# A change to a kernel

A Trainium2 kernel in raw Bass. Each change is traced through the code before it is run; then its result is given, and at the end why.

## The inputs

From the reference program:

~~~python
D_MODEL = 2048
BATCH = 1
SEQ = 256
DEPTH = 1
ATTN_WIDTH = D_MODEL // 2
ATTN_HEAD_DIM = 128
ATTN_HEADS = ATTN_WIDTH // ATTN_HEAD_DIM
DILATED_BRANCHES = ((128, 1), (512, 4), (2048, 16))
ROPE_THETA = 500000.0
ROPE_DIM = ATTN_HEAD_DIM // 4
HG_WIDTH = D_MODEL - ATTN_WIDTH
HG_EXPAND = 128
HG_HEADS = HG_WIDTH // HG_EXPAND
HG_CHUNK = 64
MIX_WIDTH = ATTN_WIDTH + HG_WIDTH
IN_COLS = 3 * ATTN_WIDTH + 4 * HG_WIDTH
D_FF = 4 * D_MODEL
N_MOD = 6
EPS = 1e-6
N_MIXERS = 3
SB_HEADS = 16
SB_HEAD_DIM = D_MODEL // SB_HEADS
SB_WIDTH = SB_HEADS * SB_HEAD_DIM
Q_BLOCK = 128
GM_CHUNK = 128
GM_GROUPS = 16
GM_WIDTH = D_MODEL
GM_GROUP_DIM = GM_WIDTH // GM_GROUPS
SSD_INNER = 2 * D_MODEL
SSD_HEAD_DIM = 64
SSD_HEADS = SSD_INNER // SSD_HEAD_DIM
SSD_GROUPS = 8
SSD_HPG = SSD_HEADS // SSD_GROUPS
SSD_STATE = 128
SSD_CONV = 4
SSD_CHUNK = 128
SSD_CONV_DIM = SSD_INNER + 2 * SSD_GROUPS * SSD_STATE
SSD_PROJ = SSD_INNER + SSD_CONV_DIM + SSD_HEADS
def setup_inputs(seed=0):
    out = dict(first_inputs(seed))
    for name, value in second_inputs(seed + 1).items():
        if name != "x":
            out[name + "_2"] = value
    return out
def setup_inputs(seed=0):
    import zlib
    import numpy as np
    out = dict(_drawn_inputs(seed))
    spreads = {}
    factors = {'norm1_w': 4.108,
     'q_norm_w': 8.0,
     'k_norm_w': 8.0,
     'attn_out_norm_w': 4.353,
     'hg_lb_logits': 6.899,
     'hg_norm_w': 6.569,
     'norm_mix_g_2': 4.396,
     'norm_mlp_g_2': 3.654,
     'sb_q_norm_g_2': 8.0,
     'sb_k_norm_g_2': 8.0}
    for name, (base, spread) in spreads.items():
        noise = np.random.default_rng([zlib.crc32(name.encode()), seed]).standard_normal(out[name].shape)
        drawn = base * np.exp(spread * noise) if base else spread * noise
        out[name] = __import__('jax').numpy.asarray(drawn.astype(out[name].dtype))
    for name, factor in factors.items():
        out[name] = (out[name] * factor).astype(out[name].dtype)
    return out
~~~

## The kernel

This version passes the check below. Parts that the changes do not touch are left out, as marked.

~~~python
from contextlib import ExitStack
import concourse.bass as bass
import numpy as np
from concourse import mybir
F32 = mybir.dt.float32
F32R = mybir.dt.float32r
I32 = mybir.dt.int32
U8 = mybir.dt.uint8
ALU = mybir.AluOpType
ACT = mybir.ActivationFunctionType
AX_X = mybir.AxisListType.X
P = 128
S, D = 256, 2048
T = S // P
KT = D // P
NC_ = 512
CH = 4
HD = 128
GH = NC_ // HD
AW = D // 2
# ... lines 21 to 23 left out
HALF = HD // 8
THETA = 500000.0
NEG = -1e30
SCALE = float(HD) ** -0.5
HG_GROUPS, AT_GROUPS, SB_GROUPS = HW // NC_, AW // NC_, D // NC_
PROJ0 = 0
OUT0 = PROJ0 + 4 * HG_GROUPS + 3 * AT_GROUPS
MLP0 = OUT0 + D // NC_
# ... lines 32 to 38 left out
SHIFT1, SCALE1, GATE1, SHIFT2, SCALE2, GATE2 = range(6)
ADA_BLOCKS = 4 * D // NC_
OUT_EARLY, WO_EARLY = 9, 9
ADA_EARLY = ADA_BLOCKS - D // NC_
ADA_SLOTS = 4 * ADA_EARLY
OUT_ORDER = WO_ORDER = [(b, k) for b in range(3) for k in (0, 1, 2)] + [(b, 3) for b in range(3)] + [(3, k) for k in range(4)]
HG1_SLOT = CH * (OUT0 - 4)
LEVEL_SLOTS = (range(HG1_SLOT, HG1_SLOT + 12),)
def ada_pieces(slot):
    def before(x):
        return 3 * x // 2 if x <= CH * 3 else 3 * CH * 3 // 2 + 2 * (x - CH * 3) - sum(v < x for r in LEVEL_SLOTS for v in r)
    last = 2 * ADA_SLOTS
    return range(min(before(slot), last), min(before(slot + 1), last))
def ada_collected(slot):
    return [n for q in ada_pieces(slot) if q % KT == KT - 1 for n in (2 * (q // KT), 2 * (q // KT) + 1)]
WIDE, NARROW, TAIL = (6, 7, 4, 5, 2, 3), (6, 7), (2, 3, 7, 4, 5)
MIX_BANKS = ((4, 5), (6, 7), (4, 5), (6, 7))
EARLY4, LATE4 = (0, 1, 2, 3, 4, 5), (6, 7)
ALL = tuple(range(KT // 2))
PIECES_BEFORE = {0: 0, 1: 4, 2: 6}
MIX_JOBS = 2 + HG_GROUPS + 2 * AT_GROUPS
POWER_OF = {0: 1, 1: 2 + 2 * AT_GROUPS, 2: MIX_JOBS + 1, 3: MIX_JOBS + 2, 5: MIX_JOBS + 3 + 2 * SB_GROUPS}
LEVELS = (1, 2, 4, 8, 16)
WIDTHS = (0, 1, 2, 4, 8, 16, 32, 64, 128)
NFINE = 1 + len(LEVELS)
NLV = len(WIDTHS)
def build(nc, a, out):
    ctx = ExitStack()
    with ctx:
        def sb(name, shape, dt=F32, c=ctx):
            return c.enter_context(nc.sbuf_tensor(name, shape, dt))
        def sem(name):
            return ctx.enter_context(nc.semaphore(name))
        X = sb("X", [P, T, D])
        to_line_a = sb("to_line_a", [P, 96])
        A_hi, A_lo = sb("A_hi", [P, KT, S], F32R), sb("A_lo", [P, KT, S], F32R)
# ... lines 75 to 83 left out
        mod = sb("mod", [P, 6, KT])
        g1, g2, gmix, zero_c, one_c = (sb(n, [P, KT]) for n in ("g1", "g2", "gmix", "zero_c", "one_c"))
# ... lines 86 to 89 left out
        ssq, rstd, mhalf = sb("ssq", [P, 8]), sb("rstd", [P, 8]), sb("mhalf", [P, 8])
        ssq_blocks = sb("ssq_blocks", [P, D // NC_, T])
# ... lines 92 to 100 left out
        QN, KN, VN, GN = (sb(n, [P, T, NC_], c=over) for n in ("QN", "KN", "VN", "GN"))
        qT, bT, kT, E0 = (sb(n, [P, GH, S], c=over) for n in ("qT", "bT", "kT", "E0"))
        AM = sb("AM", [P, 3, GH, P], c=over)
        over.close()
        start = ExitStack()
        MS = sb("MS", [P, 2, D], c=start)
# ... lines 107 to 109 left out
        ACC = sb("ACC", [P, T, D])
        RE, SQ = sb("RE", [P, T, NC_]), sb("SQ", [P, T, NC_])
        gate_w = sb("gate_w", [P, 2, D])
        SEL = sb("SEL", [P, 7 * 32])
        ada_ring = X[:, :, :].rearrange("p t (h n) -> p (t h) n", n=2 * NC_)
# ... lines 115 to 118 left out
        PS = ctx.enter_context(nc.psum_tensor("PS", [P, 8, NC_], F32))
        params_in, bcast_in, x_in = sem("params_in"), sem("bcast_in"), sem("x_in")
        sbw_in, w_rdy = sem("sbw_in"), sem("w_rdy")
        raw_in = [sem(f"raw_in{j}") for j in range(CH)]
        hi_rdy, lo_rdy, chunk_done = sem("hi_rdy"), sem("lo_rdy"), sem("chunk_done")
        pool_const, dve_const, act_const, pe_const = (sem(n) for n in ("pool_const", "dve_const", "act_const", "pe_const"))
        ada_in = [sem(f"ada_in{j}") for j in range(CH)]
        ada_used, ada_sum, arg_rdy = sem("ada_used"), sem("ada_sum"), sem("arg_rdy")
        ring_in = [sem(f"ring_in{j}") for j in range(CH)]
        parts_rdy = sem("parts_rdy")
        gate_w_in, gate_w_used = [sem(f"gate_w_in{i}") for i in range(2)], sem("gate_w_used")
        ring_used, sel_rdy, mod_mm, mod_rdy = (sem(n) for n in ("ring_used", "sel_rdy", "mod_mm", "mod_rdy"))
        sum_rdy, rstd_rdy = sem("sum_rdy"), sem("rstd_rdy")
        y_rdy, x_block, row_rdy = sem("y_rdy"), sem("x_block"), sem("row_rdy")
        g_rdy, a_tr, a_hi, a_lo = sem("g_rdy"), sem("a_tr"), sem("a_hi"), sem("a_lo")
        pair_read = [sem(f"pair_read{i}") for i in range(3)]
        gate_diag, gate_mm, gate_rdy = sem("gate_diag"), sem("gate_mm"), sem("gate_rdy")
        relu_rdy, sq_rdy, h_tr, h_hi, h_lo, acc_read = (sem(n) for n in ("relu_rdy", "sq_rdy", "h_tr", "h_hi", "h_lo", "acc_read"))
        q_sig, f_rdy, g_sig, lv_wide = (sem(n) for n in ("q_sig", "f_rdy", "g_sig", "lv_wide"))
        hg_tr, lv_rdy, lv_mm, lv_cp = (sem(n) for n in ("hg_tr", "lv_rdy", "lv_mm", "lv_cp"))
        o_mm, o_sq, o_out = sem("o_mm"), sem("o_sq"), sem("o_out")
# ... lines 140 to 146 stand in the diff
        def mix_part(j):
            return {"steps": (2 * j, 2 * j + 1), "first": 2 * j, "banks": MIX_BANKS[j]}
        def bank(i, lo=0, hi=NC_):
            return PS[:, i, lo:hi]
        def heads_t(tile, i):
            return tile[:, 2 * i:2 * i + 2, :].rearrange("p h s -> p (h s)")
        def split_hi(act, B, j):
            act.wait_ge(raw_in[j], 16 * (B + 1))
            if not isinstance(B, int) or B >= 1:
                act.wait_ge(chunk_done, 4 * (B - 1) + j + 1)
            act.activation(w_hi[:, j, :, :], raw[:, j, :, :], ACT.Copy).then_inc(hi_rdy, 1)
        def split_lo(dve, B, j):
# ... lines 159 to 165 stand in the diff
                    h, l = hi(k, t), lo(k, t)
                    first, last = start and k == 0, stop and k == CH - 1
# ... lines 168 to 181 stand in the diff
            if turned is not None:
                pe.wait_ge(a_lo, KT // 2 * turned + 2 * (j + 1))
            chunk(pe, B, j, pair, lambda k, t: A_hi[:, CH * j + k, P * t:P * t + P],
                  lambda k, t: A_lo[:, CH * j + k, P * t:P * t + P], j == 0, j == CH - 1)
        def turn_pe(pe, n, src, steps=ALL, first=0, banks=WIDE):
            for pos, i in enumerate(steps):
                if n in PIECES_BEFORE and pos % 2 == 0 and n != 1:
                    pe.wait_ge(y_rdy, PIECES_BEFORE[n] + pos // 2 + 1)
                if pos >= len(banks):
                    pe.wait_ge(a_lo, KT // 2 * n + first + pos - len(banks) + 1)
                for q in range(4):
                    kt, t = 2 * i + q // 2, q % 2
                    mm = pe.transpose(bank(banks[pos % len(banks)], P * q, P * q + P), src[:, t, kt * P:kt * P + P], ident[:, :])
                mm.then_inc(a_tr, 1)
        def block_steps(b):
            return {"steps": (2 * b, 2 * b + 1), "first": 2 * b}
        def normalise(act, src, dst, c):
            for t in range(T):
                cols = slice(NC_ * c, NC_ * c + NC_)
                ins = act.activation(dst[:, t, cols], src[:, t, cols], ACT.Copy, scale=rstd[:, t:t + 1])
            ins.then_inc(y_rdy, 1)
        def columns(i, k):
            return slice(S * k, S * k + S), slice(2 * i + k, 2 * i + k + 1)
        def turn_act(act, n, g, s=None, tmp=None, steps=ALL, first=0, banks=WIDE, norm=None, between=None):
            if norm:
                act.wait_ge(rstd_rdy, POWER_OF[n])
                for c in (0, 1):
                    normalise(act, *norm, c)
            for pos, i in enumerate(steps):
                if norm and pos in (2, 4) and 2 * len(steps) == KT:
                    normalise(act, *norm, pos // 2 + 1)
                act.wait_ge(a_tr, KT // 2 * n + first + pos + 1)
                src, hi = bank(banks[pos % len(banks)]), A_hi[:, 2 * i:2 * i + 2, :].rearrange("p k s -> p (k s)")
                if s is not None and pos >= 2:
                    act.wait_ge(a_lo, KT // 2 * n + first + pos - 1)
                for k in range(2):
                    c, kt = columns(i, k)
                    if s is None:
                        ins = act.activation(hi[:, c], src[:, c], ACT.Copy, scale=g[:, kt])
                    else:
                        act.activation(tmp[:, pos % 2, c], src[:, c], ACT.Identity, bias=s[:, kt], scale=g[:, kt])
                if s is not None:
                    act.drain()
                    ins = act.activation(hi, tmp[:, pos % 2, :], ACT.Copy)
                ins.then_inc(a_hi, 1)
                if between and pos in between:
                    between[pos]()
        def turn_dve(dve, n, g, s=None, tmp=None, steps=ALL, first=0, banks=WIDE, between=None):
            dve.drain()
            for pos, i in enumerate(steps):
                dve.wait_ge(a_hi, KT // 2 * n + first + pos + 1)
                src, hi, lo = (bank(banks[pos % len(banks)]), *(x[:, 2 * i:2 * i + 2, :].rearrange("p k s -> p (k s)")
                                                              for x in (A_hi, A_lo)))
                if s is None:
                    for k in range(2):
                        c, kt = columns(i, k)
                        ins = dve.scalar_tensor_tensor(out=lo[:, c], in0=src[:, c], scalar=g[:, kt], in1=hi[:, c].bitcast(F32),
                                                       op0=ALU.mult, op1=ALU.subtract)
                else:
                    ins = dve.tensor_tensor(lo, tmp[:, pos % 2, :], hi.bitcast(F32), ALU.subtract)
                ins.then_inc(a_lo, 1)
                if between and pos in between:
                    between[pos]()
            dve.drain()
# ... lines 246 to 249 left out
        def rsqrt(dve, w, mul, add, meanwhile=None):
            dve.drain()
            dve.tensor_scalar(ssq[:, 0:w], ssq[:, 0:w], mul, add, ALU.mult, ALU.add).then_inc(sum_rdy, 1)
# ... lines 253 to 258 left out
        def _(sp):
# ... lines 260 to 273 left out
            sp.dma_start(X[:, :, :], a["x"].rearrange("a (t p) d -> p (a t) d", p=P)).then_inc(x_in, 16)
# ... lines 275 to 286 left out
            sp.wait_ge(y_rdy, 4)
# ... lines 288 to 298 left out
            def square(B0, w, order, ada):
                v = w.rearrange("a (j k p) (b n) -> p (a j) k b n", j=CH, p=P, n=NC_)
                for pos, (b, k) in enumerate(order):
# ... lines 302 to 306 left out
                    if ada and pos == 2 * CH - 1:
# ... lines 308 to 311 left out
                        sp.dma_start(X[:, :, :], a["x"].rearrange("a (t p) d -> p (a t) d", p=P)).then_inc(x_in, 16)
            def mlp(M, w1, w2, gates):
# ... lines 314 to 322 left out
                def gate_rows(k, half):
                    if not isinstance(k, int):
                        sp.wait_ge(gate_w_used, k - 1)
                    sp.dma_start(gate_w[:, half, :], ada_g[:, k, GATE2, :]).then_inc(gate_w_in[half], 16)
# ... lines 327 to 356 left out
            for b in range(D // NC_):
                cols = slice(NC_ * b, NC_ * b + NC_)
                sp.wait_ge(acc_read, 4 * 2 * NU + 2 * 2 - 3 + b)
                sp.dma_start(out[:, :, cols].rearrange("a (t p) n -> p (a t) n", p=P), X[:, :, cols]).then_inc(stored, 16)
            sp.wait_ge(stored, 16 * D // NC_)
# ... lines 362 to 373 left out
        def _(pool):
            def const(ins):
                ins.then_inc(pool_const, 1)
# ... lines 377 to 383 left out
            for f in range(HALF):
                ins = pool.memset(invf[:, f:f + 1], float(np.float32(THETA ** (-2.0 * f / (2 * HALF)))))
# ... lines 386 to 397 left out
            def power(i):
                pool.wait_ge(sum_rdy, i + 1)
                pool.tensor_tensor(rstd[:, :], ssq[:, :], mhalf[:, :], ALU.pow).then_inc(rstd_rdy, 1)
# ... lines 401 to 403 left out
            for t in range(T):
                pool.memset(ACC[:, t, :], 0.0).then_inc(acc_read, 1)
            for b in range(D // NC_):
                cols = slice(NC_ * b, NC_ * b + NC_)
# ... lines 408 to 412 left out
                pool.tensor_tensor(X[:, :, cols], X[:, :, cols], ACC[:, :, cols], ALU.add).then_inc(x_block, 1)
# ... lines 414 to 416 left out
        def _(act):
# ... lines 418 to 424 left out
            def hg_own(g, B0, s):
                if s == 4:
                    act.wait_ge(chunk_done, 4 * (B0 + 1))
                    act.activation(KN[:, :, :], PS[:, 0:2, :], ACT.Sigmoid).then_inc(q_sig, 1)
                if s == 8:
                    act.wait_ge(chunk_done, 4 * (B0 + 2))
                    act.wait_ge(pair_read[0], AT_GROUPS + 3 * g + 1)
                    act.activation(KN[:, :, :], PS[:, 2:4, :], ACT.Sigmoid).then_inc(pair_read[1], 1)
                if s == 11:
# ... lines 434 to 440 left out
                    c.then_inc(pair_read[1], 1)
                if s == 12:
                    act.wait_ge(chunk_done, 4 * (B0 + 3))
# ... lines 444 to 447 left out
                    act.activation(VN[:, :, :], PS[:, 0:2, :], ACT.Copy).then_inc(pair_read[0], 1)
                if s == 14:
# ... lines 450 to 454 left out
                    for dst, mul, add, done in ((E0, lb1, lb, f_rdy), (kT, lb1_n, lb1, pair_read[0])):
                        for h in range(GH):
                            hh = GH * g + h
                            ins = act.activation(dst[:, h, :], bank(h // 2, S * (h % 2), S * (h % 2) + S), ACT.Identity,
                                                 bias=add[:, hh:hh + 1], scale=mul[:, hh:hh + 1])
                        ins.then_inc(done, 1)
            def wide_copy(g, l):
# ... lines 462 to 464 left out
                if w == P:
                    ins = act.activation(AM[:, 2, :, :].rearrange("p h s -> p (h s)"), bank(b), ACT.Copy)
                else:
                    for r in range(0, P, 2 * w):
                        ins = act.activation(AM[r:r + w, 0:2, :, r + w:r + 2 * w].rearrange("p r h s -> p (r h) s"),
                                             PS[r:r + w, b:b + 2, :].rearrange("p b (h s) -> p (b h) s", s=P)[:, :, r + w:r + 2 * w],
                                             ACT.Copy)
                ins.then_inc(lv_wide, 1)
            def hg_stage(g, B0, s):
                if s - 1 in range(NFINE, NLV):
                    wide_copy(g, s - 1)
                if s == 0:
                    act.wait_ge(chunk_done, 4 * (B0 + 4))
# ... lines 478 to 483 left out
            def from_pair(dst, p, func, by_row):
                if not by_row:
                    return act.activation(dst[:, :, :], PS[:, 2 * p:2 * p + 2, :], func)
                for t in range(T):
                    ins = act.activation(dst[:, t, :], bank(2 * p + t), func, scale=row_r[:, t:t + 1])
                return ins
            def at_own(n, B0, s, by_row=False):
                if s == 4:
# ... lines 492 to 494 left out
                    act.wait_ge(chunk_done, 4 * (B0 + 1))
                    from_pair(QN, 0, ACT.Square, by_row).then_inc(sq_act, 1)
                if s == 8:
                    act.wait_ge(chunk_done, 4 * (B0 + 2))
                    from_pair(KN, 1, ACT.Square, by_row).then_inc(sq_act, 1)
                if s == 10:
# ... lines 501 to 507 left out
                    c.then_inc(pair_read[0], 1)
                if s == 11:
# ... lines 510 to 512 left out
                    c.then_inc(pair_read[1], 1)
            E0f = E0[:, :, :].rearrange("p h s -> p (h s)")
            AMf = AM[:, :, :, :].rearrange("p r h s -> p (r h s)")
            def at_stage(n, B0, s, stick):
                if s == 0:
                    act.wait_ge(chunk_done, 4 * (B0 + 3))
                    if not isinstance(n, int) or n:
                        act.wait_ge(pv_mm, 4 * n)
                    from_pair(VN, 2, ACT.Copy, stick).then_inc(pair_read[2], 1)
# ... lines 522 to 575 left out
            for pos in range(OUT_EARLY):
# ... lines 577 to 580 left out
                if pos in (2, 4):
                    for b in (pos - 2, pos - 1):
                        gate(b, b, (QN, KN)[b // 2][:, b % 2, :])
            turn_act(act, 1, gmix, **mix_part(3))
            for pos in range(OUT_EARLY, CH * 4):
                split_hi(act, OUT0 + 1 + pos // CH, pos % CH)
            def mlp(m, M):
                def relu(B, U, pair):
                    act.wait_ge(chunk_done, 4 * (B + 1))
                    if not isinstance(U, int) or U:
                        act.wait_ge(sq_rdy, U)
                    if m == 0:
                        act.activation(RE[:, :, :], PS[:, pair:pair + 2, :], ACT.Relu).then_inc(relu_rdy, 1)
                    else:
                        for t in range(T):
                            ins = act.activation(RE[:, t, :], bank(pair + t), ACT.Relu, scale=rstd[:, t:t + 1])
                        ins.then_inc(relu_rdy, 1)
# ... lines 598 to 601 left out
                def turn(U, par):
                    act.wait_ge(h_tr, U + 1)
                    act.activation(H_hi[:, par, :, :].rearrange("p k s -> p (k s)"), PS[:, 6:8, :],
                                   ACT.Copy).then_inc(h_hi, 1)
                def down(B, U, par, end=False):
                    for j in range(CH):
                        if not end:
                            split_hi(act, B + 1, j)
                        if j == 1 and par is not None:
                            turn(U + 1, par)
# ... lines 612 to 616 left out
                for j in range(CH):
                    split_hi(act, M + 2, j)
                    if j == 1:
                        turn(NU * m, 0)
                relu(M + 1, NU * m + 1, 0)
                down(M + 2, NU * m, 1)
                with act.Fori(0, NU // 2 - 1) as i:
                    for e in range(2):
# ... lines 625 to 631 stand in the diff
                if b in (1, 2):
                    split_hi(act, QKV0, b - 1)
            for b in (0, 1):
                turn_act(act, 3, colB[:, RB["nmix"][0]:RB["nmix"][0] + KT], banks=(6, 7) if b else (0, 1), **block_steps(b))
            for b in (2, 3):
                split_hi(act, QKV0, b)
                turn_act(act, 3, colB[:, RB["nmix"][0]:RB["nmix"][0] + KT], banks=(6, 7) if b else (0, 1), **block_steps(b))
            def sb_group(g, first):
# ... lines 640 to 649 left out
            turn_act(act, 4, one_c, steps=LATE4, first=len(EARLY4), banks=NARROW)
            for j in range(CH):
                split_hi(act, WO0 + 3, j)
            for b in range(4):
                split_hi(act, MLP1, b)
                turn_act(act, 5, colB[:, RB["nmlp"][0]:RB["nmlp"][0] + KT], banks=NARROW, **block_steps(b))
            mlp(1, MLP1)
        @block.vector
        def _(dve):
            d = dve.drain
            def root(junk):
                for t in range(T):
                    dve.tensor_tensor_reduce(junk[:, t, :], X[:, t, :], X[:, t, :], 1.0, 0.0, ALU.mult, ALU.add,
                                             ssq[:, t:t + 1])
                rsqrt(dve, T, 1.0 / D, EPS)
            rtf = rt[:, :, :].rearrange("p i n -> p (i n)")
            def block_squares(b, ready=0):
                if ready:
                    dve.wait_ge(x_block, ready)
                for t in range(T):
                    xs = X[:, t, NC_ * b:NC_ * (b + 1)]
                    d()
                    dve.tensor_tensor_reduce(rtf, xs, xs, 1.0, 0.0, ALU.mult, ALU.add, ssq_blocks[:, b, t:t + 1])
            def root_of_blocks():
                d()
                dve.tensor_reduce(ssq[:, 0:T], ssq_blocks[:, :, :].rearrange("p b t -> p t b"), AX_X, ALU.add)
# ... lines 676 to 747 left out
            for h in range(2):
                for k in range(KT):
                    sl = ada_raw[:, k % CH, :]
                    dve.wait_ge(ada_in[k % CH], 16 * (h * (KT // CH) + k // CH + 1))
                    if k == 0:
                        ins = dve.tensor_scalar(MS[:, h, :], sl, sc[:, k:k + 1], None, ALU.mult)
                    else:
                        ins = dve.scalar_tensor_tensor(out=MS[:, h, :], in0=sl, scalar=sc[:, k:k + 1],
                                                       in1=MS[:, h, :], op0=ALU.mult, op1=ALU.add)
                    ins.then_inc(ada_used, 1)
                    dve.wait_ge(ada_used, CH + KT * h + k + 1)
            def modulation(sec0, sec1, b=6):
                n = KT * (sec1 - sec0)
                dve.tensor_tensor(mod[:, sec0:sec1, :].rearrange("p s k -> p (s k)"), bank(b, 0, n),
                                  colA[:, KT * sec0:KT * sec1], ALU.add).then_inc(mod_rdy, 1)
            def scale(g_, sec, nm):
                r0 = RA[nm][0]
                d()
                dve.scalar_tensor_tensor(out=g_[:, :], in0=mod[:, sec, :], scalar=1.0, in1=colA[:, r0:r0 + KT],
                                         op0=ALU.add, op1=ALU.mult).then_inc(g_rdy, 1)
# ... lines 768 to 770 left out
            def ada_collect(n, acc):
# ... lines 772 to 774 left out
                ins = dve.tensor_reduce(ada_part[:, n, :], rtf.rearrange("p (b c) -> p b c", c=32), AX_X, ALU.add)
                if n in (D // NC_ - 1, ADA_EARLY - 1, ADA_BLOCKS - 1):
                    ins.then_inc(parts_rdy, 1)
                d()
            def ada_sums(q):
                k, acc = q % KT, ada_acc[:, q // KT % 2, :, :].rearrange("p c n -> p (c n)")
                dve.wait_ge(ring_in[q % CH], 16 * (q // CH + 1))
                if k == 0:
                    ins = dve.tensor_scalar(acc, ada_ring[:, q % CH, :], sc[:, k:k + 1], None, ALU.mult)
                else:
                    dve.wait_ge(ring_used, q)
                    ins = dve.scalar_tensor_tensor(out=acc, in0=ada_ring[:, q % CH, :], scalar=sc[:, k:k + 1],
                                                   in1=acc, op0=ALU.mult, op1=ALU.add)
                ins.then_inc(ring_used, 1)
            def selector(Z):
# ... lines 790 to 793 left out
                for c in (64, 96):
                    d()
                    ins = dve.tensor_tensor(Z[:, 96:128], Z[:, 96:128], ident[:, c:c + 32], ALU.add)
                ins.then_inc(sel_rdy, 1)
# ... lines 798 to 808 left out
            def hg_own(g, B0, s):
                if s == 5:
                    dve.wait_ge(q_sig, g + 1)
                    dve.scalar_tensor_tensor(out=QN[:, :, :], in0=PS[:, 0:2, :], scalar=SCALE, in1=KN[:, :, :],
                                             op0=ALU.mult, op1=ALU.mult).then_inc(pair_read[0], 1)
                if s == 14:
                    dve.wait_ge(f_rdy, g + 1)
                    dve.wait_ge(pair_read[1], AT_GROUPS + 3 * g + 2)
# ... lines 817 to 822 left out
            def grow(w, g, then):
                half = w // 2
                pair = totals(half, g).rearrange("p (n two) -> p n two", two=2)
# ... lines 826 to 829 left out
                dve.tensor_tensor(k_lo, k_lo, pair[:, :, 1:2].to_broadcast([P, n, half]), ALU.mult).then_inc(then, 1)
                if w < P:
                    dve.tensor_tensor(totals(w, g), pair[:, :, 0], pair[:, :, 1], ALU.mult)
            def hg_stage(g, B0, s):
                if s == 1:
                    dve.wait_ge(g_sig, g + 1)
                    dve.tensor_tensor(GN[:, :, :], PS[:, 2:4, :], GN[:, :, :], ALU.mult).then_inc(pair_read[1], 1)
# ... lines 837 to 854 left out
                if s == 11:
# ... lines 856 to 859 left out
                    if g == 0:
                        dve.wait_ge(y_rdy, PIECES_BEFORE[2])
# ... lines 862 to 866 left out
            def head_norm(n, which, tile, b, scale2, rotate, by_row, meanwhile):
# ... lines 868 to 874 left out
                ins = dve.tensor_tensor(wide(tile[:, :, :]), wide(PS[:, b:b + 2, :]),
                                        rstd[:, 0:8].unsqueeze(2).to_broadcast([P, 8, HD]), ALU.mult)
                if rotate:
# ... lines 878 to 887 left out
                    for t in range(T):
# ... lines 889 to 891 left out
                        ins = dve.tensor_tensor(v[:, :, HALF:2 * HALF], r[2], r[3], ALU.add)
                ins.then_inc(n_rdy, 1)
# ... lines 894 to 904 left out
            def at_stage(n, s, stick, col, between=None):
# ... lines 906 to 915 left out
                if s >= 2 and s % 2 == 0 and s <= 2 * GH:
# ... lines 917 to 929 left out
                    else:
# ... lines 931 to 940 left out
                        for t, (c0, c1_) in enumerate(((0, 128), (128, 384))):
                            pp = E0f[:, 384 + c0:384 + c1_]
                            ins = dve.tensor_tensor_reduce(pp, pp, count[:, c0:c1_], 1.0, 0.0, ALU.mult, ALU.add,
                                                           l_[:, t:t + 1])
                        ins.then_inc(p_rdy, 1)
# ... lines 946 to 963 left out
            for i, (kind, idx, B0, nb) in enumerate(groups):
                for s in range(CH * nb):
# ... lines 966 to 981 left out
                    if kind == "hg" and idx == 0:
# ... lines 983 to 991 left out
                        if s == 14:
                            dve.wait_ge(mod_mm, 1)
                            modulation(GATE1, SHIFT2, 4)
            split_lo(dve, OUT0, CH - 1)
            def tail(n, stick, col, turn, g_, steps, banks, B, splits):
                turn_dve(dve, turn, g_, steps=steps, banks=banks)
# ... lines 998 to 1002 left out
            def gate_block(n, b, sec, dst):
                dve.tensor_tensor(dst.rearrange("p (k c) -> p k c", c=P), ident[:, :].unsqueeze(1).to_broadcast([P, 4, P]),
                                  mod[:, sec, 4 * b:4 * b + 4].unsqueeze(2).to_broadcast([P, 4, P]),
                                  ALU.mult).then_inc(gate_diag, 1)
            def out_block(b):
                dve.wait_ge(gate_rdy, b + 1)
                dve.wait_ge(x_in, 32)
                dve.wait_ge(chunk_done, CH * OUT0 + last_of(OUT_ORDER, b))
                p = b % 3
                dve.tensor_tensor(VN[:, :, :], PS[:, 2 * p:2 * p + 2, :],
                                  (QN, KN)[b // 2][:, b % 2, :].unsqueeze(1).to_broadcast([P, T, NC_]),
                                  ALU.mult).then_inc(pair_read[p], 1)
                d()
                xs = X[:, :, NC_ * b:NC_ * (b + 1)]
                dve.tensor_tensor(xs, xs, VN[:, :, :], ALU.add)
                block_squares(b)
                d()
            for pos in range(OUT_EARLY):
                hg_stage(1, OUT0 - 4, pos + 1)
                if pos:
                    split_lo(dve, OUT0 + 1 + (pos - 1) // CH, (pos - 1) % CH)
# ... lines 1024 to 1028 left out
                ada_slot(CH * OUT0 + pos)
            hg_stage(1, OUT0 - 4, 11)
            turn_dve(dve, 1, gmix, **mix_part(3))
            for b in range(3):
                split_lo(dve, OUT0 + 3, b)
                out_block(b)
            split_lo(dve, OUT0 + 3, 3)
            dve.wait_ge(mod_mm, 2)
            modulation(SHIFT2, GATE2)
# ... lines 1038 to 1044 stand in the diff
                    if not isinstance(U, int) or U:
                        dve.wait_ge(h_tr, U)
                    other = RE[:, :, :] if m else PS[:, pair:pair + 2, :]
                    dve.tensor_tensor(SQ[:, :, :], other, RE[:, :, :], ALU.mult).then_inc(sq_rdy, 1)
                def gate_sum(pair, half):
                    d()
                    dve.wait_ge(gate_w_in[half], 16 * (pair + 1))
                    acc = ada_acc[:, :, :, :].rearrange("p a c n -> p (a c n)")
                    c = sc[:, bass.ds(2 * pair + half, 1)]
                    dve.scalar_tensor_tensor(out=acc, in0=gate_w[:, half, :], scalar=c, in1=acc,
                                             op0=ALU.mult, op1=ALU.add).then_inc(gate_w_used, 1)
                def up(B, U, pair=None):
                    for j in range(CH):
                        split_lo(dve, B + 1, j)
                        if pair is not None and j == 1:
                            gate_sum(pair, 0)
                    square(U, 0)
                def turn(U, par):
                    dve.wait_ge(h_hi, U + 1)
                    flat = "p k s -> p (k s)"
                    dve.tensor_tensor(H_lo[:, par, :, :].rearrange(flat), PS[:, 6:8, :],
                                      H_hi[:, par, :, :].rearrange(flat).bitcast(F32), ALU.subtract).then_inc(h_lo, 1)
                def down(B, U, par, pair=None):
                    for j in range(CH):
# ... lines 1069 to 1071 left out
                        dve.tensor_tensor(ac, ac, PS[:, b:b + 2, :], ALU.add).then_inc(acc_read, 1)
                        if j == 1 and par is not None:
                            turn(U + 1, par)
                        if pair is not None and j == 3:
                            gate_sum(pair, 1)
# ... lines 1077 to 1079 left out
                for j in range(CH):
                    split_lo(dve, M + 2, j)
                    if j == 1:
                        turn(NU * m, 0)
# ... lines 1084 to 1088 left out
                    dve.memset(ada_acc[:, :, :, :].rearrange("p a c n -> p (a c n)"), 0.0)
                    with dve.Fori(0, turns) as i:
                        for e in range(2):
                            up(M + 3 + 4 * i + 2 * e, 2 + 2 * i + e, 2 * i + e)
                            down(M + 4 + 4 * i + 2 * e, 1 + 2 * i + e, e, 2 * i + e)
                    for n in range(ADA_EARLY, ADA_BLOCKS):
                        ada_collect(n, ada_acc[:, (n - ADA_EARLY) // 2, n % 2, :])
                with dve.Fori(turns, NU // 2 - 1) as i:
                    for e in range(2):
# ... lines 1098 to 1103 stand in the diff
            def mix_steps(b):
                turn_dve(dve, 3, colB[:, RB["nmix"][0]:RB["nmix"][0] + KT],
                         banks=(6, 7) if b else (0, 1), **block_steps(b))
            d()
            dve.wait_ge(mod_mm, 3)
            modulation(GATE2, GATE2 + 1)
            d()
            gate_block(4, 0, GATE2, DG[:, 0, :])
            for b in range(4):
                cols = slice(NC_ * b, NC_ * (b + 1))
# ... lines 1114 to 1118 left out
                dve.wait_ge(chunk_done, 4 * (QKV0 - 1) + b + 1)
                pb = pairs[1 + b % 2]
                dve.tensor_tensor(ACC[:, :, cols], ACC[:, :, cols], PS[:, pb:pb + 2, :], ALU.add).then_inc(acc_read, 1)
# ... lines 1122 to 1132 left out
            dve.tensor_copy(row_r[:, :], rstd[:, 0:T]).then_inc(row_rdy, 1)
# ... lines 1134 to 1152 left out
            def wo_block(b):
                dve.wait_ge(chunk_done, CH * WO0 + last_of(WO_ORDER, b))
                xs, p = X[:, :, NC_ * b:NC_ * (b + 1)], b % 3
                dve.tensor_tensor(xs, xs, PS[:, 2 * p:2 * p + 2, :], ALU.add).then_inc(pair_read[p], 1)
# ... lines 1157 to 1172 left out
            for b in range(4):
                cols, pb = slice(NC_ * b, NC_ * (b + 1)), pairs[1 + b % 2]
                dve.wait_ge(chunk_done, 4 * (END - 1) + b + 1)
                dve.tensor_tensor(X[:, :, cols], X[:, :, cols], PS[:, pb:pb + 2, :], ALU.add).then_inc(acc_read, 1)
        @block.tensor
        def _(pe):
            used = [0, 0, 0]
            def take(p):
                if not isinstance(used[p], int) or used[p]:
                    pe.wait_ge(pair_read[p], used[p])
# ... lines 1183 to 1188 left out
            for h in range(2):
                pe.wait_ge(ada_used, CH + KT * (h + 1))
                for k in range(KT):
                    mm = pe.matmul(bank(6, KT * h + k, KT * h + k + 1), MS[:, h, k * P:k * P + P],
                                   ones[:, 0:1], start=True, stop=True)
                mm.then_inc(ada_sum, 1)
            def mod_columns(n0, n1, Z, b=6):
                pe.wait_ge(sel_rdy, 1)
                for r in range(4):
                    rhs = ada_part[:, n0:n1, :].rearrange("p n (c r) -> p (n c) r", r=4)[:, :, r]
                    mm = pe.matmul(bank(b, 0, 4 * (n1 - n0)), Z[:, 96 - 32 * r:224 - 32 * r], rhs,
                                   start=r == 0, stop=r == 3)
                mm.then_inc(mod_mm, 1)
            def turn_group(src, first_bank):
                for i in range(2):
                    for q in range(4):
                        h, t = 2 * i + q // 2, q % 2
                        mm = pe.transpose(bank(first_bank + i, P * q, P * q + P), src[:, t, HD * h:HD * (h + 1)], ident[:, :])
                return mm
            def hg_own(g, s):
# ... lines 1209 to 1211 left out
                if s == 13:
                    take(0)
                    turn_group(KN, 0).then_inc(hg_tr, 1)
            def hg_stage(g, s):
                if s < NLV:
                    l, b = s, level_bank(s, g)
                    if l == 0:
                        pe.wait_ge(pair_read[0], AT_GROUPS + 3 * g + 3)
                        pe.wait_ge(pair_read[1], AT_GROUPS + 3 * g + 2)
# ... lines 1221 to 1224 left out
                    else:
# ... lines 1226 to 1232 left out
                        else:
                            pe.wait_ge(pair_read[2], AT_GROUPS)
                            pe.wait_ge(mod_rdy, 2)
                    q_ = bT if l else qT
                    for h in range(GH):
                        if WIDTHS[l] == P:
                            mm = pe.matmul(bank(b, P * h, P * h + P), kT[:, h, 0:P], q_[:, h, P:S], start=True, stop=True)
                        else:
                            for t in range(T):
                                cols = slice(P * t, P * t + P)
                                mm = pe.matmul(bank(b + t, P * h, P * h + P), kT[:, h, cols], q_[:, h, cols], start=True, stop=True)
                    mm.then_inc(lv_mm, 1)
                if s == 10:
                    pe.wait_ge(lv_wide, (NLV - NFINE) * (g + 1))
                    pe.wait_ge(pair_read[0], AT_GROUPS + 3 * g + 2)
                    for h in range(GH):
                        cols = slice(HD * h, HD * (h + 1))
                        pe.matmul(bank(6, P * h, P * h + P), AM[:, 0, h, :], VN[:, 0, cols], start=True, stop=True)
                        pe.matmul(bank(7, P * h, P * h + P), AM[:, 2, h, :], VN[:, 0, cols], start=True, stop=False)
                        mm = pe.matmul(bank(7, P * h, P * h + P), AM[:, 1, h, :], VN[:, 1, cols], start=False, stop=True)
                    mm.then_inc(o_mm, 1)
            def at_own(n, s):
# ... lines 1255 to 1257 left out
                if s == 11:
                    pe.wait_ge(n_rdy, 2 * n + 2)
                    turn_group(KN, 2).then_inc(n_tr, 1)
            E0f = E0[:, :, :].rearrange("p h s -> p (h s)")
            AMf = AM[:, :, :, :].rearrange("p r h s -> p (r h s)")
            def at_stage(n, s, stick):
                if s >= 1 and s % 2 == 1 and s <= 2 * GH - 1:
# ... lines 1265 to 1270 left out
                    if stick:
                        pe.matmul(bank(6, 0, S), kT[:, h, 0:P], qT[:, h, :], start=True, stop=True)
                        mm = pe.matmul(bank(6, S, S + P), kT[:, h, P:S], qT[:, h, P:S], start=True, stop=True)
                    else:
                        pe.matmul(bank(6, 0, P), qT[:, h, 0:P], kT[:, h, 0:P], start=True, stop=True)
                        mm = pe.matmul(bank(6, P, 3 * P), qT[:, h, P:S], kT[:, h, :], start=True, stop=True)
                    mm.then_inc(s_mm, 1)
                if s >= 2 and s % 2 == 0 and s <= 2 * GH:
# ... lines 1279 to 1282 left out
                    if stick:
                        L = E0f[:, 384:768]
# ... lines 1285 to 1287 left out
                        mm = pe.matmul(bank(7, S, S + P), below[:, :], L[:, S:S + P], start=True, stop=True)
                    else:
                        for i in range(3):
                            mm = pe.transpose(bank(7, P * i, P * i + P), E0f[:, 384 + P * i:512 + P * i], ident[:, :])
                    mm.then_inc(pT_mm, 1)
                if s >= 3 and s % 2 == 1 and s <= 2 * GH + 1:
                    h = (s - 3) // 2
                    cols = slice(HD * h, HD * (h + 1))
                    if h == 0:
                        pe.wait_ge(pair_read[2], n + 1)
# ... lines 1298 to 1300 left out
                    pe.matmul(bank(7, HD, 2 * HD), AMf[:, 2 * P:3 * P], VN[:, 1, cols], start=False, stop=True).then_inc(pv_mm, 1)
            def turn(n, src, **parts):
                turn_pe(pe, n, src, **parts)
# ... lines 1304 to 1306 left out
            for i, (kind, idx, B0, nb) in enumerate(groups):
                prev_used = list(used)
                for s in range(CH * nb):
# ... lines 1310 to 1313 left out
                    if i:
# ... lines 1315 to 1317 left out
                        else:
                            if s == 1:
                                for p in range(2):
                                    pe.wait_ge(pair_read[p], prev_used[p])
# ... lines 1322 to 1326 left out
                    if kind == "hg" and idx == 1:
                        if s in (12, 13):
                            pe.wait_ge(y_rdy, PIECES_BEFORE[1] + s - 11)
# ... lines 1330 to 1333 left out
                        if s in (12, 13, 14):
                            turn(1, MIX, **mix_part(s - 12))
                        if s == 15:
                            hg_stage(1, 0)
            def tail(n, stick, turned, steps, B, order, early):
                for p in range(2):
                    pe.wait_ge(pair_read[p], used[p])
                at_stage(n, 1, stick)
                pe.wait_ge(pv_out, 4 * n)
                pe.wait_ge(pair_read[2], used[2])
                turn(turned, MIX, steps=steps, banks=TAIL)
                for s in range(2, 12):
                    if s - 2 < early:
                        pe.wait_ge(a_lo, KT // 2 * turned + min(len(steps), 2 * (s - 1)))
                        square_chunk(pe, B, order, s - 2, take)
# ... lines 1349 to 1354 left out
            for pos in range(CH * 4):
                if pos < 3:
                    pe.wait_ge(a_lo, KT // 2 + 2 * (pos + 1))
                if pos == 6:
                    pe.wait_ge(gate_rdy, 4)
                if pos == OUT_EARLY:
                    pe.wait_ge(o_out, 2)
                    turn(1, MIX, **mix_part(3))
                    pe.wait_ge(a_lo, 2 * KT // 2)
# ... lines 1364 to 1370 stand in the diff
                    for b in (pos - 2, pos - 1):
                        gate_spread(b, b, E0f[:, NC_ * (b % 2):NC_ * (b % 2 + 1)])
            def mlp(m, M):
                def up(B, U, turned=None, pair=0, turn_last=False):
                    if turned is None and not turn_last:
                        pe.wait_ge(sq_rdy, U)
                    for j in range(CH):
                        a_chunk(pe, B, j, pair, turned)
                        if turned == 5 and j == 0:
# ... lines 1380 to 1382 left out
                def turn_unit(U):
# ... lines 1384 to 1386 left out
                    turn_group(SQ, 6).then_inc(h_tr, 1)
                def down(B, U, par, turn_next, gates=False):
# ... lines 1389 to 1392 left out
                    for j in range(CH):
                        pe.wait_ge(acc_read, 4 * U + 2 * m + j + 1)
                        chunk(pe, B, j, pairs[1 + j % 2], lambda k, t: H_hi[:, par, k, P * t:P * t + P],
# ... lines 1396 to 1403 left out
                up(M, NU * m, (2, 5)[m], pair=pairs[2])
                up(M + 1, NU * m + 1, turn_last=True)
                down(M + 2, NU * m, 0, True)
                with pe.Fori(0, NU // 2 - 1) as i:
                    for e in range(2):
                        up(M + 3 + 4 * i + 2 * e, NU * m + 2 + 2 * i + e)
                        down(M + 4 + 4 * i + 2 * e, NU * m + 1 + 2 * i + e, 1 - e, True)
                down(M + 2 * NU - 1, NU * m + NU - 1, 1, False, m == 0)
            def mix_turn(b):
                pe.wait_ge(x_block, b + 1)
                if b == 1:
                    pe.wait_ge(gate_rdy, 8)
                if b > 1:
                    pe.wait_ge(a_lo, 3 * KT // 2 + 2 * b)
                turn(3, X, banks=(6, 7) if b else (0, 1), **block_steps(b))
            turn(2, ACC)
            mlp(0, MLP0)
            def sb_group(base, g, first):
                B0, n = QKV0 + 3 * g, AT_GROUPS + g
                used[0], used[1], used[2] = base[0] + g, base[1] + g, base[2] + g
                for s in range(12):
                    if s % CH == 0:
                        take(s // CH)
                    if first and s == 0:
                        pe.wait_ge(a_lo, 3 * KT // 2 + 2)
                    a_chunk(pe, B0 + s // CH, s % CH, pairs[s // CH], 3 if first and s < CH else None)
                    if first and s < 2:
                        mix_turn(s + 2)
                    if not first:
                        if s == 1:
                            for p in range(2):
                                pe.wait_ge(pair_read[p], base[p] + g)
# ... lines 1436 to 1445 left out
            turn(4, MIX, steps=LATE4, first=len(EARLY4), banks=NARROW)
            pe.wait_ge(a_lo, 5 * KT // 2)
            def mlp_turn(b):
                pe.wait_ge(pair_read[b % 3], used[b % 3] - (b == 0))
                if b:
                    pe.wait_ge(a_lo, 5 * KT // 2 + 2 * b)
                turn(5, X, banks=NARROW, **block_steps(b))
            for pos in range(WO_EARLY, CH * 4):
                square_chunk(pe, WO0, WO_ORDER, pos, take)
# ... lines 1455 to 1462 left out
def proj_columns():
    cols = [part * AW + g * NC_ for g in range(AT_GROUPS) for part in range(3)]
    return cols + [3 * AW + part * HW + g * NC_ for g in range(HG_GROUPS) for part in range(4)]
# ... lines 1466 to 1481 left out
~~~

## The check

Each version is built for the chip and then run in the instruction-level simulator with its race detector on. The run must end, and the outputs must be finite and agree with the reference within bounds. A version can fail by a data race, a semaphore race, a deadlock, NaN or inf, wrong values, a read of memory that it has not written, or a refusal by the build. The simulator fills memory that was never written with NaN and refuses most reads of bytes that still belong to an earlier tile. The race detector takes semaphore waits and drains, with what follows from them, as order. Queue order serves between TensorE's matmuls and transposes, except in the row-tile case below; on another engine it does not order a compute instruction's write after an earlier compute instruction's read, whatever the distance. It also counts as data races, when nothing orders them, two engines on one PSUM bank and 32-partition quadrant, reads included; two matmuls from different row tiles of one tiling mode into one bank and quadrant; and two Pool instructions in which different Q7 cores both read or both write the same 16 partitions, the cores being counted from each operand's start partition. A wait on an engine's compute instruction covers its earlier compute instructions. Most reads of SBUF or PSUM bytes last written under another tensor's name are refused, padding included.

## Change 1, to the kernel above

~~~diff
--- before.py
+++ after.py
@@ -140,7 +140,7 @@
         sq_act, n_rdy, n_tr = sem("sq_act"), sem("n_rdy"), sem("n_tr")
         s_mm, s_max, p_exp, p_rdy, pT_mm, pT_rdy, pv_mm, pv_out = (
             sem(n) for n in ("s_mm", "s_max", "p_exp", "p_rdy", "pT_mm", "pT_rdy", "pv_mm", "pv_out"))
-        stored = sem("stored")
+        stored, out_half = sem("stored"), sem("out_half")
         pairs = (0, 2, 4)
         def hg_cols(g):
             return MIX[:, :, AW + NC_ * g:AW + NC_ * (g + 1)]
@@ -159,7 +159,7 @@
             dve.wait_ge(hi_rdy, 4 * B + j + 1)
             dve.tensor_tensor(w_lo[:, j, :, :], raw[:, j, :, :], w_hi[:, j, :, :].bitcast(F32),
                               ALU.subtract).then_inc(lo_rdy, 1)
-        def chunk(pe, B, j, pair, hi, lo, start, stop):
+        def chunk(pe, B, j, pair, hi, lo, start, stop, half=None):
             pe.wait_ge(lo_rdy, 4 * B + j + 1)
             for t in range(T):
                 for k in range(CH):
@@ -168,14 +168,16 @@
                     pe.matmul(bank(pair + t), h, w_hi[:, j, k, :], start=first, stop=False)
                     pe.matmul(bank(pair + t), h, w_lo[:, j, k, :], start=False, stop=False)
                     mm = pe.matmul(bank(pair + t), l, w_hi[:, j, k, :], start=False, stop=last)
+                if half is not None and t == 0:
+                    mm.then_inc(half, 1)
             mm.then_inc(chunk_done, 1)
-        def square_chunk(pe, B0, order, pos, take):
+        def square_chunk(pe, B0, order, pos, take, half=None):
             b, k = order[pos]
             mine = [x for x, (b_, _) in enumerate(order) if b_ == b]
             if pos == mine[0]:
                 take(b % 3)
             chunk(pe, B0 + pos // CH, pos % CH, pairs[b % 3], lambda i, t: A_hi[:, CH * k + i, P * t:P * t + P],
-                  lambda i, t: A_lo[:, CH * k + i, P * t:P * t + P], pos == mine[0], pos == mine[-1])
+                  lambda i, t: A_lo[:, CH * k + i, P * t:P * t + P], pos == mine[0], pos == mine[-1], half)
         def last_of(order, b):
             return max(x for x, (b_, _) in enumerate(order) if b_ == b) + 1
         def a_chunk(pe, B, j, pair, turned=None):
@@ -625,7 +627,7 @@
                         up(M + 3 + 4 * i + 2 * e, NU * m + 2 + 2 * i + e)
                         down(M + 4 + 4 * i + 2 * e, NU * m + 1 + 2 * i + e, e)
             act.wait_ge(g_rdy, 2)
-            turn_act(act, 2, g2, mod[:, SHIFT2, :], SQ, norm=(X, ACC))
+            turn_act(act, 2, g2, mod[:, SHIFT2, :], SQ)
             mlp(0, MLP0)
             for b in range(4):
                 gate(4 + b, b, (SQ, RE)[b // 2][:, b % 2, :])
@@ -1038,7 +1040,18 @@
             scale(g2, SCALE2, "norm2")
             for j in range(3):
                 split_lo(dve, MLP0, j)
-            out_block(3)
+            for t in range(T):
+                dve.wait_ge(out_half, 1)
+                if t:
+                    dve.wait_ge(chunk_done, CH * (OUT0 + 4))
+                ins = dve.tensor_tensor(VN[:, t, :], bank(t), KN[:, 1, :], ALU.mult)
+                if t:
+                    ins.then_inc(pair_read[0], 1)
+                xs = X[:, t, NC_ * 3:NC_ * 4]
+                d()
+                dve.tensor_tensor(xs, xs, VN[:, t, :], ALU.add)
+                d()
+                dve.tensor_tensor_reduce(rtf, xs, xs, 1.0, 0.0, ALU.mult, ALU.add, ssq_blocks[:, 3, t:t + 1])
             def mlp(m, M, total):
                 def square(U, pair):
                     dve.wait_ge(relu_rdy, U + 1)
@@ -1098,6 +1111,11 @@
                         up(M + 3 + 4 * i + 2 * e, NU * m + 2 + 2 * i + e)
                         down(M + 4 + 4 * i + 2 * e, NU * m + 1 + 2 * i + e, e)
             root_of_blocks()
+            for c in range(4):
+                for t in range(T):
+                    cols = slice(NC_ * c, NC_ * c + NC_)
+                    ins = dve.tensor_scalar(ACC[:, t, cols], X[:, t, cols], rstd[:, t:t + 1], None, ALU.mult)
+                ins.then_inc(y_rdy, 1)
             turn_dve(dve, 2, g2, mod[:, SHIFT2, :], SQ)
             split_lo(dve, MLP0, 3)
             mlp(0, MLP0, ACC)
@@ -1364,7 +1382,7 @@
                 if pos == CH * 3 - 1:
                     pe.wait_ge(parts_rdy, 2)
                     mod_columns(D // NC_, ADA_EARLY, SEL[:, :])
-                square_chunk(pe, OUT0, OUT_ORDER, pos, take)
+                square_chunk(pe, OUT0, OUT_ORDER, pos, take, out_half if pos == CH * 4 - 1 else None)
                 if pos < OUT_EARLY:
                     hg_stage(1, pos + 1 if pos < OUT_EARLY - 1 else 10)
                 if pos in (2, 4):
~~~

### Trace

1. Hunks in order.
 - Semaphore `out_half` is added.
 - `chunk` takes `half`: after the `t == 0` pass it adds one increment.
 - `square_chunk` forwards `half`.
 - ACT: `turn_act(act, 2, ...)` loses `norm=(X, ACC)`, and with it the `rstd_rdy` wait, the ACC writes and four `y_rdy` increments.
 - DVE: `out_block(3)` becomes a loop over t on banks 0 and 1, VN, KN[:,1], X, rtf, ssq_blocks and pair_read[0].
 - DVE after `root_of_blocks()`: eight `tensor_scalar` from X to ACC, and four `y_rdy` increments.
 - PE passes `out_half` at pos 15 only.

2. Does `mm.then_inc(half, 1)` sit on the right matmul? The `if` is inside `for t`, after `for k`. At t=0 `mm` is the k=3 product `l` by `w_hi` into bank(pair). At pos 15 `OUT_ORDER[15]` is (3,3), b%3=0, pair 0, `mine` is 12..15 and `stop` is true. So bank 0 is complete when the increment fires. The t=1 `mm` is another instruction and carries `chunk_done`. Each matmul has one increment, and out_half ends at 1 with a single producer; both DVE waits ask for 1.

3. PSUM overlap. DVE reads `bank(0)` while PE still writes bank 1. The Trainium skill's PSUM page makes a collision a matter of bank and quadrant, so different banks are safe. For t=1, `CH * (OUT0 + 4)` equals CH*OUT0+16, which is `CH * OUT0 + last_of(OUT_ORDER, 3)`. Bank 1 is therefore read only after the whole chunk.

4. The removed waits of `out_block(3)`. `gate_rdy` 4 protects KN[:,1,:], written by ACT at pos 4 (b=3 uses `(QN, KN)[1][:, 1, :]`). DVE now has `out_half`. PE executes `if pos == 6: pe.wait_ge(gate_rdy, 4)` before pos 15, so out_half carries that order. `x_in` 32 was already waited for by DVE in `out_block(0)`. Both are replaced by something printed.

5. Hazards inside the loop. The VN[:,t] write follows out_block(2)'s read of VN, and that call ends in `d()`. Multiply, d, add, d, reduce: each read of VN and X has a drain before it. At t=1 the first `d()` stands between the rtf write of t=0 and that of t=1. The trailing `d()` of out_block is gone; the next statement executed is `root_of_blocks()`, which opens with `d()` before reading `ssq_blocks`. Shapes are [P,512] throughout, with one PSUM input at most. KN needs no broadcast for a single t.

6. pair_read[0] count. The old block gave one increment; the new one gives one, at t=1, and it covers the earlier t=0 multiply. `used` is unaffected by the change. MLP's `up(M + 1, ...)` uses pair 0 after PE has passed `y_rdy`, which follows all DVE reads of banks 0 and 1.

7. Could PE at pos 15 need something DVE gives only after its wait? `split_lo(dve, OUT0 + 3, 3)` comes before the loop, and so do the MLP0 splits 0..2, whose ACT halves wait on `chunk_done` up to 4*(OUT0+3)+3, met by pos 14. `take(0)` at pos 12 needs out_block(0), which is also earlier. No cycle.

8. The `y_rdy` arithmetic. `PIECES_BEFORE[2]` is 6. PE at turn 2 waits at pos 0,2,4,6 for 7,8,9,10. DVE increments at c=0,1,2,3 give 7,8,9,10. Steps 2c and 2c+1 read kt 4c..4c+3, columns 512c..512c+511, which are exactly `cols`. The increment is on t=1 and covers t=0.

9. Is `y_rdy` now a semaphore race, having two engines as producers? Values up to 6 come earlier. DVE itself executes `dve.wait_ge(y_rdy, PIECES_BEFORE[2])` in hg_stage at s=11, g=0, so all six are in before DVE adds the seventh. PE's waits for 5 and 6 precede its OUT chunks and hence out_half. No wait can be met by a mixture.

10. rstd on DVE. `tensor_scalar` reads `rstd[:, t:t+1]`, written by Pool's `power`. `root_of_blocks` ends in left-out lines, as does `rsqrt` after the `sum_rdy` increment. The deciding `rstd_rdy` wait is not printed. What is printed points to one: `rsqrt` has a `meanwhile` argument, and `head_norm` multiplies by `rstd[:, 0:8]` on DVE. The point stays open as a small risk; nothing printed shows it missing.

11. ACC bytes. ACC is allocated after `over.close()`, so it can share bytes with QN, KN, VN and GN (four of 4 KiB against 16 KiB). Does any access to those outlast the DVE writes? DVE's own are drained by `root_of_blocks` and `rsqrt`. ACT's are covered because DVE's `turn_dve(dve, 1, gmix, **mix_part(3))` waits `a_hi` from ACT's turn 1, after which ACT only runs `split_hi` until turn 2. PE's reads of VN and KN precede pos 15, and out_half covers them. Every ACC byte is written under the name ACC before PE transposes it: c 0..3 and t 0..1 fill [P,2,2048].

12. Pool's later `memset(ACC)`. Its own wait lies in left-out lines 401 to 403. It has to follow PE's transposes in either version, and those follow the new DVE writes through `y_rdy`. X reads by DVE precede the same increments, so Pool's later X update has the same chain.

13. ACT after the removal. Its first SQ write as `tmp` waits `a_tr` 17, given by PE after `y_rdy` 7, given by DVE after rstd. That is later than the old wait, so bytes SQ may share with qT or bT are free. `mod` and g2 come through `g_rdy` 2: modulation, then `scale` with its `d()`. ACT no longer reads rstd or X here, so nothing else hung on the removed wait.

14. Progress at turn 2. DVE issues all four pieces before `turn_dve`; PE transposes; ACT makes hi; DVE makes lo. PE's pos 6 reuse of bank 6 waits `a_lo` 17, given at DVE's pos 0. PE's banks 2 to 7 were last read by DVE's blocks, its `modulation` or its turn 1, all before `y_rdy` 7. The chain runs forward.

15. Legality and values. `tensor_scalar(..., rstd[:, t:t+1], None, ALU.mult)` has the same form as the MS line: fp32, SBUF to SBUF, a [P,1] scalar. The product is the one ACT made with `scale=rstd`, and X is complete, block 3 included.

16. Weighing. The riskiest new access is DVE's read of bank 0 while PE is mid-chunk, closed by `if half is not None and t == 0` together with the separate bank for t=1. Second is the rstd read, resting on an unprinted wait. No printed line leads to a failure, so the forecast is a pass.

Verdict before the run: it passes the check (chance of passing: 88 in 100).

### Result

The version failed with a data race.

~~~text
PsumBankConflict: PSUM bank conflict (core 0): PE WRITE(PS) and the earlier Activation READ(PS) both use PSUM bank 4, partitions 0-31, and nothing orders them: the earlier instruction is Activation instruction #220 and engine PE is only synchronized with Activation instructions through #218.
Prior Instruction I-1609 : ACT Activation out=[dt.float32@SQ_set+256:[[1024, 128], [1, 256]]] in=[dt.float32@PS_set+2304:[[4096, 128], [1, 256]], dt.float32@mod_set+53:[[96, 128], [1, 1]], dt.float32@g2_set+5:[[16, 128], [1, 1]], 0] func=ActivationFunctionType.Identity 
Current Instruction I-7006 :  PE Matmult wait:S[lo_rdy]>=73 out=[dt.float32@PS_set+2048:[[4096, 128], [1, 512]]] in=[dt.float32r@w_hi_set:[[8192, 128], [1, 512]], dt.float32r@A_hi_set:[[4096, 128], [1, 128]]] start_tensor_calc=True stop_tensor_calc=False tile_size=(128, 128) tile_position=(0, 0) 
~~~

## Trying a fix

The message pairs ACT #220, reading bank 4 at offset 2304 with `g2` column 5 (turn 2, pos 2, k=1), with PE's matmul at offset 2048 under `lo_rdy` 73, the first chunk of `up(M, ...)` in MLP0. `a_chunk` waits for `a_lo` 16+2=18, which covers pos 0 and 1 only, yet `WIDE` puts pos 2 and 3 in banks 4 and 5, which `pair=pairs[2]` rewrites. Formerly ACT gave `y_rdy` 10 at its pos 4, after those reads, and PE's turn waited for it at pos 6. Dropping `norm=(X, ACC)` moved that increment to DVE, before the turn. PE needs `a_lo` 20 before writing the pair: DVE's pos 3 follows ACT's `a_hi` 20. Turn 5 uses `NARROW`, banks 6 and 7, so only m == 0 needs it.

~~~diff
--- before.py
+++ after.py
@@ -1420,4 +1420,6 @@
                         if gates and j >= 2:
                             mix_turn(j - 2)
+                if m == 0:
+                    pe.wait_ge(a_lo, KT + 4)
                 up(M, NU * m, (2, 5)[m], pair=pairs[2])
                 up(M + 1, NU * m + 1, turn_last=True)
~~~

`a_lo` 20 follows all ACT reads of banks 4 and 5 in turn 2, so both halves of the first chunk are ordered. All eight steps' transposes are issued before the wait, and neither ACT nor DVE needs the MLP chunk to reach pos 3, so no cycle arises. Banks 2 and 3 are covered by the later waits up to 24. The remaining risk is another order that ACT's old `y_rdy` carried into left-out lines, or the unprinted `rstd_rdy` wait. Chance of passing: 87 in 100.

The patched version passed the check.

The run confirms that `a_lo` 20 orders the reported reads and that no second fault shows in the check; the patched version was not run on a chip. The patch cures the fault and keeps the whole change. It gives up letting the first MLP chunk run beside turn 2's pos 2 and 3, and it also waits for DVE's low parts there, where `a_hi` 20 beside the existing `a_lo` 18 would order ACT's reads.

## Why change 1 failed

The deciding rule is that two engines on one PSUM bank and quadrant need an order even when one of them reads; it stands in the check and on the Trainium skill's PSUM page. Before the change the order came from PE's wait for `y_rdy` 10, since ACT's queue put the `normalise` that gave it after the reads. That page makes an overlap a hardware error with wrong reads, so on a chip the result can be wrong too (not run).

The trace in hindsight. Step 13 stopped short at "so nothing else hung on the removed wait". It looked at the removed `rstd_rdy` wait and at what ACT itself reads and writes, not at what the removed `y_rdy` increments had told PE about ACT's earlier reads.

Step 8 matched the counts 7 to 10 but did not ask after which of ACT's reads they had been signalled before the change. Step 14 checked PE's reuse of bank 6 and stopped at "The chain runs forward". Step 6 examined pair 0 for the second unit and skipped the first, which has `pair=pairs[2]` printed. Setting `WIDE` beside that pair and computing the first chunk's `a_lo` wait would have shown the race.

Step 16 therefore ranked the wrong access as riskiest, and its "No printed line leads to a failure" is false. The checks of bank 0 against bank 1 and of `pair_read[0]` in steps 2, 3 and 6 hold against the printed lines.

To carry over. When a change moves a semaphore's increments to another engine, check at each wait on it which earlier reads and writes by the old engine that wait had ordered, PSUM bank reads among them, as well as whether the counts still match.
